# A change to a kernel

A Trainium2 kernel in Tile for eight cores. Each change is traced through the code before it is run; then its result is given, and at the end why.

## The inputs

From the reference program:

~~~python
D_MODEL = 1024
BATCH = 1
SEQ = 2048
DEPTH = 1
GRID_W = 64
NA_HEADS = 8
NA_HEAD_DIM = 64
NA_WIDTH = NA_HEADS * NA_HEAD_DIM
NA_ROWS = 8
NA_COLS = 16
RET_HEADS = 4
RET_QK_DIM = 64
RET_V_DIM = 2 * RET_QK_DIM
RET_QK_WIDTH = RET_HEADS * RET_QK_DIM
RET_V_WIDTH = RET_HEADS * RET_V_DIM
RET_CHUNK = 128
ROPE_BASE = 10000.0
MIX_WIDTH = NA_WIDTH + RET_V_WIDTH
IN_WIDTH = 3 * NA_WIDTH + 2 * RET_QK_WIDTH + 2 * RET_V_WIDTH
D_FF = 4 * D_MODEL
EPS = 1e-6
NEG = -1e30
kernel_name = 'hybrid_natten_retention_encoder'
F32 = jnp.float32
_drawn_inputs = setup_float32
def setup_float32(seed: int = 0) -> dict:
    key = jax.random.key(0)
    ks = jax.random.split(key, 12)
    base_decay = -(5.0 + jnp.arange(RET_HEADS, dtype=F32)) * float(np.log(2.0))
    x = jax.random.normal(ks[0], (BATCH, SEQ, D_MODEL), F32)
    w_in = jax.random.normal(ks[1], (DEPTH, D_MODEL, IN_WIDTH), F32) * D_MODEL ** -0.5
    w_out = jax.random.normal(ks[2], (DEPTH, MIX_WIDTH, D_MODEL), F32) * MIX_WIDTH ** -0.5
    na_rpb = jax.random.normal(ks[3], (DEPTH, NA_HEADS, 2 * NA_ROWS - 1, 2 * NA_COLS - 1), F32) * 0.02
    ret_decay_fwd = base_decay[None] + 0.05 * jax.random.normal(ks[4], (DEPTH, RET_HEADS), F32)
    ret_decay_bwd = base_decay[None] + 0.05 * jax.random.normal(ks[5], (DEPTH, RET_HEADS), F32)
    ret_norm_gain = 1.0 + 0.02 * jax.random.normal(ks[6], (DEPTH, RET_V_WIDTH), F32)
    norm_mix = 1.0 + 0.02 * jax.random.normal(ks[7], (DEPTH, D_MODEL), F32)
    norm_mlp = 1.0 + 0.02 * jax.random.normal(ks[8], (DEPTH, D_MODEL), F32)
    w_up = jax.random.normal(ks[9], (DEPTH, D_MODEL, D_FF), F32) * D_MODEL ** -0.5
    w_down = jax.random.normal(ks[10], (DEPTH, D_FF, D_MODEL), F32) * D_FF ** -0.5
    norm_final = 1.0 + 0.02 * jax.random.normal(ks[11], (D_MODEL,), F32)
    return {'x': x, 'w_in': w_in, 'w_out': w_out, 'na_rpb': na_rpb,
            'ret_decay_fwd': ret_decay_fwd, 'ret_decay_bwd': ret_decay_bwd,
            'ret_norm_gain': ret_norm_gain, 'norm_mix': norm_mix, 'norm_mlp': norm_mlp,
            'w_up': w_up, 'w_down': w_down, 'norm_final': norm_final}
def setup_float32(seed=0):
    import zlib
    import numpy as np
    out = dict(_drawn_inputs(seed))
    spreads = {}
    factors = {'na_rpb': 45.176,
     'ret_norm_gain': 6.505,
     'norm_mix': 3.152,
     'norm_mlp': 10.913,
     'norm_final': 7.988}
    for name, (base, spread) in spreads.items():
        noise = np.random.default_rng([zlib.crc32(name.encode()), seed]).standard_normal(out[name].shape)
        drawn = base * np.exp(spread * noise) if base else spread * noise
        out[name] = __import__('jax').numpy.asarray(drawn.astype(out[name].dtype))
    for name, factor in factors.items():
        out[name] = (out[name] * factor).astype(out[name].dtype)
    return out
def setup_inputs():
    return {k: jnp.asarray(v).astype(jnp.bfloat16) for k, v in setup_float32(0).items()}
~~~

## The kernel

This version passes the check below. Parts that the changes do not touch are left out, as marked.

~~~python
import numpy as np
import ml_dtypes
import concourse.bass as bass
import concourse.tile as tile
from concourse import mybir
from concourse.libnrt import (PhysicalAddress, get_dma_mask_from_physical,
                               logical_to_physical_core_id)
F32 = mybir.dt.float32
BF16 = mybir.dt.bfloat16
ALU = mybir.AluOpType
ACTF = mybir.ActivationFunctionType
GROUPS = [list(range(8))]
NEG = -1e30
EPS = 1e-6
PADF, TW, HW_ = 32, 40, 672
def input_shard_spec():
    return {"x": (None, ("core_a", "core_b", "hbm"), None)}
def _consts():
    bf = ml_dtypes.bfloat16
    eye = np.eye(128, dtype=np.float32)
    flip = eye.reshape(4, 32, 128)[:, ::-1].reshape(128, 128)
    ident = np.concatenate([eye, flip], 1).astype(bf)
# ... lines 23 to 55 left out
    cst = np.concatenate([ri_, rj_, cols], 1).astype(np.float32)
# ... lines 57 to 81 left out
NENG = 8
def kernel(tc, ins, outs):
# ... lines 84 to 89 left out
    cst_d = nc.inline_tensor(cst_np, name="cstc")
    percore_d = nc.inline_tensor(percore_np, name="percorec")
    pid = nc.partition_id()
    POOL = mybir.EngineType.Pool
    cache = {}
    from contextlib import ExitStack
    with ExitStack() as es:
        cp = es.enter_context(tc.tile_pool(name="cp", bufs=1))
        wp = es.enter_context(tc.tile_pool(name="wp", bufs=7))
        psA = es.enter_context(tc.tile_pool(name="psA", bufs=4, space=bass.MemoryType.PSUM))
        psB = es.enter_context(tc.tile_pool(name="psB", bufs=2, space=bass.MemoryType.PSUM))
        psC = es.enter_context(tc.tile_pool(name="psC", bufs=2, space=bass.MemoryType.PSUM))
        dp = es.enter_context(tc.tile_pool(name="dp", bufs=1, space=bass.MemoryType.DRAM))
        es.enter_context(tc.manual_schedule())
        ees = es.enter_context(ExitStack())
        ep = ees.enter_context(tc.tile_pool(name="ep", bufs=1))
        wk = ees.enter_context(tc.tile_pool(name="wk", bufs=2))
        KEEP = {"gmf", "ident", "gmix", "xt", "fing", "junk", "mT", "epst", "wo"}
        def T(shape, dt, name):
            return (cp if name in KEEP else ep).tile(shape, dt, name=name)
        def PS(pool, tag, cols=512, dt=F32):
            return pool.tile([128, cols], dt, name=tag, tag=tag)
        nc.scalar.preload_act_table_set("natural_log_exp_and_others")
        xt = T([128, 2, 1024], BF16, "xt")
        xv = x[0].rearrange("(t p) d -> p t d", p=128)
        nc.sync.dma_start(out=xt[:, 0, :], in_=xv[:, 0, :])
        nc.scalar.dma_start(out=xt[:, 1, :], in_=xv[:, 1, :])
        wv = w_in[0].rearrange("(k p) n -> p k n", p=128)
        def wtile():
            return wp.tile([128, 8, 512], BF16, name="wch", tag="wch")
        identt = T([128, 256], BF16, "ident")
        nc.sync.dma_start(out=identt[:], in_=ident_d[:])
        ident, flip = identt[:, 0:128], identt[:, 128:256]
        gmix = T([128, 16], BF16, "gmix")
        gmf = T([128, 8], F32, "gmf")
        nc.scalar.dma_start(out=gmix[:, 0:8], in_=ins["norm_mix"][0].rearrange("(k p) -> p k", p=128))
        w_g = {}
        for g in (1, 2, 0, 3, 4, 5):
            w_g[g] = wtile()
        for hh in range(2):
            nc.sync.dma_start(out=w_g[1][:, :, hh * 256:(hh + 1) * 256], in_=wv[:, :, 512 + hh * 256:512 + (hh + 1) * 256])
        for g in (2, 0):
            nc.sync.dma_start(out=w_g[g][:], in_=wv[:, :, g * 512:(g + 1) * 512])
        epst = T([128, 1], F32, "epst")
        rps = T([8, HW_], BF16, "rps")
        nc.vector.memset(rps[:], 0.0)
        nc.vector.memset(epst[:], EPS)
        nc.gpsimd.dma_start(
            out=rps[:, PADF:PADF + 600].rearrange("h (r c) -> h r c", c=TW)[:, :, 0:31],
            in_=ins["na_rpb"][0])
        z12 = T([128, 12], BF16, "z12")
        nc.gpsimd.dma_start(out=z12[:, 0:4], in_=ins["ret_decay_fwd"][0:1, :].broadcast_to([128, 4]))
        nc.gpsimd.dma_start(out=z12[:, 4:8], in_=ins["ret_decay_bwd"][0:1, :].broadcast_to([128, 4]))
        rpd = dp.tile([8, HW_], BF16, name="rpd")
        nc.gpsimd.dma_start(out=rpd[:], in_=rps[:])
        cst = T([128, 272], F32, "cst")
        nc.gpsimd.dma_start(out=cst[:], in_=cst_d[:])
        pcs = T([128, 272], F32, "pcs")
        nc.gpsimd.dma_start(out=pcs[:], in_=percore_d[bass.ds(pid, 1), :, :].rearrange("o p f -> (o p) f"))
        qz = T([128, 2, 4, 2, 128], BF16, "qz")
        nc.gpsimd.memset(qz[:], 0.0)
        qpad = T([128, 2, 2, 2, 128], BF16, "qpad")
        nc.gpsimd.memset(qpad[:], 0.0)
        kwin = T([128, 3, 4, 256], BF16, "kwin")
        vw = T([120, 2, 4, 512], BF16, "vw")
        sall = T([128, 8, 512], BF16, "sall")
# ... lines 156 to 159 left out
        for ri in range(4):
            base = rpd[:]
            src = bass.AP(tensor=base.tensor, offset=base.offset + PADF + (3 - ri) * TW + 15 - 8 - 31,
                          ap=[[1, 32], [HW_, 8], [1, 488]])
            nc.gpsimd.dma_start(out=brw[ri * 32:(ri + 1) * 32, :, :], in_=src)
        mask = T([128, 2, 480], BF16, "mask")
        nc.gpsimd.dma_start(out=mask[:], in_=mask_d[bass.ds(pid, 1), :, :, :].rearrange("o p h f -> (o p) h f"))
        bias = T([128, 2, 8, 480], BF16, "bias")
        hT = T([128, 8, 256], BF16, "hT")
        ss = T([128, 2], F32, "ss")
# ... lines 170 to 172 left out
        def transpose_1024(src, dst, t, goff, split=False):
            for h2 in range(2):
                pt = PS(psC, "pt", 512, BF16)
                for k in range(4):
                    c0 = (4 * h2 + k) * 128
                    nc.tensor.transpose(pt[:, k * 128:(k + 1) * 128], src[:, c0:c0 + 128], ident[:])
                if split and h2 == 1:
                    for k in range(4):
                        nc.scalar.activation(out=dst[:, 4 + k, t * 128:(t + 1) * 128], in_=pt[:, k * 128:(k + 1) * 128], func=ACTF.Copy,
                                             scale=gmf[:, 4 + k:5 + k])
                    continue
                ks = slice(4 * h2, 4 * h2 + 4)
                nc.vector.tensor_tensor(out=dst[:, ks, t * 128:(t + 1) * 128], in0=pt[:].rearrange("p (k c) -> p k c", k=4),
                                        in1=gmix[:, goff + 4 * h2:goff + 4 * h2 + 4].unsqueeze(2).broadcast_to([128, 4, 128]), op=ALU.mult)
        for t in range(2):
            nc.scalar.activation(out=junk[:], in_=xt[:, t, :], func=ACTF.Square, accum_out=ss[:, t:t + 1])
            nc.scalar.activation(out=rstd[:, t:t + 1], in_=ss[:, t:t + 1], func=ACTF.Ln, scale=1.0 / 1024, bias=epst[:])
            nc.scalar.activation(out=rstd[:, t:t + 1], in_=rstd[:, t:t + 1], func=ACTF.Exp, scale=-0.5)
            nc.vector.tensor_scalar(out=xs[:, t, :], in0=xt[:, t, :], scalar1=rstd[:, t:t + 1], scalar2=None, op0=ALU.mult)
        nc.vector.tensor_copy(out=gmf[:], in_=gmix[:, 0:8])
        for t in range(2):
            transpose_1024(xs[:, t, :], hT, t, 0, split=True)
        lg = T([128, 12], F32, "lg")
        nc.vector.tensor_copy(out=z12[0:64, 8:12], in_=z12[0:64, 0:4])
        nc.vector.tensor_copy(out=z12[64:128, 8:12], in_=z12[64:128, 4:8])
        nc.scalar.activation(out=lg[:], in_=z12[:], func=ACTF.Exp)
        nc.scalar.activation(out=lg[:], in_=lg[:], func=ACTF.Ln, scale=-1.0, bias=1.0)
        xz = T([128, 2, 4, 2], F32, "xz")
        for kind in range(2):
            for d in range(2):
                j = kind * 2 + d
                nc.vector.tensor_scalar(out=xz[:, kind, :, d], in0=lg[:, 4 * d:4 * d + 4], scalar1=cst[:, 256 + j:257 + j],
                                        scalar2=None, op0=ALU.mult)
        a01 = T([128, 2, 4], F32, "a01")
        for j in range(2):
            nc.vector.tensor_scalar(out=a01[:, j, :], in0=lg[:, 8:12], scalar1=cst[:, 260 + j:261 + j], scalar2=None, op0=ALU.mult)
        wst = T([128, 4, 8], F32, "wst")
        nc.vector.tensor_tensor(out=wst[:], in0=pcs[:, 256:264].unsqueeze(1).broadcast_to([128, 4, 8]),
                                in1=lg[:, 8:12].unsqueeze(2).broadcast_to([128, 4, 8]), op=ALU.mult)
        nc.scalar.activation(out=xz[:], in_=xz[:], func=ACTF.Exp)
        nc.scalar.activation(out=a01[:], in_=a01[:], func=ACTF.Exp)
        nc.scalar.activation(out=wst[:], in_=wst[:], func=ACTF.Exp)
        nc.vector.tensor_tensor(out=wst[:], in0=wst[:], in1=pcs[:, 264:272].unsqueeze(1).broadcast_to([128, 4, 8]), op=ALU.mult)
        dmat = T([128, 4, 128], F32, "dmat")
        for h in range(4):
            tmpd = wk.tile([128, 128], F32, name="tmpd")
            nc.vector.tensor_scalar(out=tmpd[:], in0=cst[:, 128:256], scalar1=lg[:, 4 + h:5 + h], scalar2=None, op0=ALU.mult)
            nc.vector.scalar_tensor_tensor(out=dmat[:, h, :], in0=cst[:, 0:128], scalar=lg[:, h:h + 1], in1=tmpd[:],
                                           op0=ALU.mult, op1=ALU.add)
        def featmajor(g, f2):
            pa = PS(psA, "pa")
            for fi in range(2):
                f = f2 * 2 + fi
                for k in range(8):
                    nc.tensor.matmul(pa[:, fi * 256:(fi + 1) * 256], lhsT=w_g[g][:, k, f * 128:(f + 1) * 128], rhs=hT[:, k, :],
                                     start=(k == 0), stop=(k == 7))
            return pa
        def tokmajor(g, t):
            pa = PS(psA, "pa")
            for k in range(8):
                nc.tensor.matmul(pa[:], lhsT=hT[:, k, t * 128:(t + 1) * 128], rhs=w_g[g][:, k, :], start=(k == 0), stop=(k == 7))
            return pa
        for f2 in range(2):
            pa = featmajor(1, f2)
            nc.scalar.copy(out=kwin[:, 1, f2 * 2:f2 * 2 + 2, :], in_=pa[:].rearrange("p (a c) -> p a c", a=2))
        for arm in tc.SwitchCoreId([POOL], n=512):
# ... lines 239 to 241 left out
            cc.remote_dma_fused([bass.RemoteDMATransfer(
                dma_engine_mask=msk, srcs=[kwin[:, 1]],
                dsts=[bass.Dst(kwin[:, 2], rid=pv_.rid, pnc=pv_.pnc, write_sem=ksem.sem),
                      bass.Dst(kwin[:, 0], rid=nx_.rid, pnc=nx_.pnc, write_sem=ksem.sem)])])
        nc.gpsimd.memset(w_g[3][:, 0, 0:1], 0.0)
        nc.sync.dma_start(out=w_g[3][:], in_=wv[:, :, 3 * 512:4 * 512])
        vt = T([128, 2, 512], BF16, "vt")
        for t in range(2):
            pa = tokmajor(2, t)
            nc.scalar.copy(out=vt[:, t, :], in_=pa[:])
        for arm in tc.SwitchCoreId([POOL], n=512):
            rank, pas, msk = _chip_info(cache, arm)
            pieces = []
            for lr in range(4):
                for hf in range(2):
                    src = vt[(lr % 2) * 64 + 24 * hf:(lr % 2) * 64 + 24 * hf + 40, lr // 2, :]
                    dsts = []
                    for slot, pa_ in ((2, pas[(rank - 1) % 8]), (1, pas[rank]), (0, pas[(rank + 1) % 8])):
                        k = slot * 4 + lr
                        dsts.append(bass.Dst(vw[(k % 3) * 40:(k % 3) * 40 + 40, hf, k // 3, :], rid=pa_.rid, pnc=pa_.pnc, write_sem=vsem.sem))
                    pieces.append(([bass.Src(src)], dsts))
            cc.remote_dma_fused([bass.RemoteDMATransfer(dma_engine_mask=msk, pieces=pieces)])
        for g in (4, 5):
            nc.gpsimd.memset(w_g[g][:, 0, 0:1], 0.0)
            nc.sync.dma_start(out=w_g[g][:], in_=wv[:, :, g * 512:(g + 1) * 512])
        nc.scalar.activation(out=dmat[:], in_=dmat[:], func=ACTF.Exp)
        diag = T([128, 32, 128], BF16, "diag")
        def mkdiag(lo, hi):
            nc.gpsimd.tensor_tensor(out=diag[:, lo:hi], in0=ident.unsqueeze(1).broadcast_to([128, hi - lo, 128]),
                                    in1=wst[:].rearrange("p h s -> p (h s)")[:, lo:hi].unsqueeze(2).broadcast_to([128, hi - lo, 128]), op=ALU.mult)
        mkdiag(0, 8)
        cc.wait_inc(ksem, 2 * NENG, acquire=[kwin[:, 0], kwin[:, 2]])
        cc.wait_inc(vsem, 3 * NENG, acquire=[vw[:]])
        mkdiag(8, 32)
        for hf in range(2):
            nc.vector.tensor_tensor(out=bias[:, hf], in0=brw[:, :, 8 - 8 * hf:488 - 8 * hf],
                                    in1=mask[:, hf].unsqueeze(1).broadcast_to([128, 8, 480]), op=ALU.add)
        for f2 in range(2):
            pa = featmajor(0, f2)
            for par in range(2):
                for fi in range(2):
                    s = slice(par * 64, par * 64 + 64)
                    o = qz[s, par, f2 * 2 + fi].rearrange("p h (r c) -> p h r c", r=4)
                    i_ = pa[s, fi * 256:(fi + 1) * 256].rearrange("p (r h c) -> p h r c", r=4, h=2)[:, :, :, ::-1]
                    if par == 0:
                        nc.scalar.activation(out=o, in_=i_, func=ACTF.Copy, scale=0.125)
                    else:
                        nc.vector.tensor_scalar(out=o, in0=i_, scalar1=0.125, scalar2=None, op0=ALU.mult)
        qkr = T([128, 2, 2, 4, 64], BF16, "qkr")
        qx = T([128, 2, 4, 2, 64], BF16, "qx")
        kz = T([128, 2, 4, 2, 64], BF16, "kz")
        rope = pcs[:, 0:256].rearrange("p (t q c d) -> p t q c d", t=2, q=2, c=2)
        raw = T([128, 2, 2, 4, 2, 32], F32, "raw")
        def tokmajor_steps(g, t):
            pa = PS(psA, "pa")
            for k in range(8):
                nc.tensor.matmul(pa[:], lhsT=hT[:, k, t * 128:(t + 1) * 128], rhs=w_g[g][:, k, :], start=(k == 0), stop=(k == 7))
                if k % 2 == 1 and k < 7:
                    yield 520
            return pa
        def f_rqk(t):
            pa = yield from tokmajor_steps(3, t)
            nc.scalar.copy(out=raw[:, t].rearrange("p q h c d -> p (q h c d)"), in_=pa[:])
            yield 520
        def rope_part(eng, kind, dst):
            m = T([128, 4, 2, 4, 32], F32, f"ropem{kind}")
            cosb = rope[:, :, kind, 0, :].unsqueeze(2).broadcast_to([128, 2, 4, 32])
            sinb = rope[:, :, kind, 1, :].unsqueeze(2).broadcast_to([128, 2, 4, 32])
            x1, x2 = raw[:, :, kind, :, 0, :], raw[:, :, kind, :, 1, :]
            eng.tensor_tensor(out=m[:, 0], in0=x1, in1=cosb, op=ALU.mult)
            eng.tensor_tensor(out=m[:, 1], in0=x2, in1=sinb, op=ALU.mult)
            yield 0
            eng.tensor_tensor(out=m[:, 2], in0=x1, in1=sinb, op=ALU.mult)
            eng.tensor_tensor(out=m[:, 3], in0=x2, in1=cosb, op=ALU.mult)
            yield 0
            qv = qkr[:, kind].rearrange("p t h (c d) -> p t h c d", c=2)
            eng.tensor_tensor(out=qv[:, :, :, 0, :], in0=m[:, 0], in1=m[:, 1], op=ALU.subtract)
            eng.tensor_tensor(out=qv[:, :, :, 1, :], in0=m[:, 2], in1=m[:, 3], op=ALU.add)
            yield 0
            for t in range(2):
                eng.tensor_tensor(
                    out=dst[:, t], in0=qkr[:, kind, t].unsqueeze(2).broadcast_to([128, 4, 2, 64]),
                    in1=xz[:, kind].unsqueeze(3).broadcast_to([128, 4, 2, 64]), op=ALU.mult)
                yield 0
        rv = T([128, 2, 512], BF16, "rv")
        def f_rv(t):
            pa = yield from tokmajor_steps(4, t)
            nc.scalar.copy(out=rv[:, t, :], in_=pa[:])
            yield 520
# ... lines 331 to 334 left out
        def f_states():
            pks = []
            for t in range(2):
                pk = PS(psA, "pa")
                for h in range(4):
                    nc.tensor.matmul(pk[:, h * 128:(h + 1) * 128], lhsT=kz[:, t, h].rearrange("p d e -> p (d e)"),
                                     rhs=rv[:, t, h * 128:(h + 1) * 128], start=True, stop=True)
                pks.append(pk)
            for h in range(4):
                hs = slice(h * 128, (h + 1) * 128)
                tmpk = wk.tile([128, 128], F32, name="tmpk")
                nc.scalar.activation(out=tmpk[:], in_=pks[0][:, hs], func=ACTF.Copy, scale=a01[:, 0, h:h + 1])
                nc.vector.scalar_tensor_tensor(out=ssend[:, h, :], in0=pks[1][:, hs], scalar=a01[:, 1, h:h + 1], in1=tmpk[:],
                                               op0=ALU.mult, op1=ALU.add)
            i1 = cc.remote_dma_broadcast_einops(sall[:], ssend[:].rearrange("p h e -> p (h e)"), remote_sem=ssem, repeat="R p f -> S p R f")
            for g in range(2):
                wt = wtile()
                nc.gpsimd.memset(wt[:, 0, 0:1], 0.0)
                nc.sync.dma_start(out=wt[:], in_=wov[:, :, g * 512:(g + 1) * 512])
                wo.append(wt)
            for t in range(2):
                nc.scalar.activation(out=kvm[:, t, :], in_=pks[1 - t][:], func=ACTF.Copy, scale=cst[:, 263 - t:264 - t])
            cc.wait_inc(ssem, i1, acquire=[sall[:]])
            yield 520
        gate = T([128, 2, 512], BF16, "gate")
        retg = T([128, 4], BF16, "retg")
        def f_gate(t):
            pa = yield from tokmajor_steps(5, t)
            th = wk.tile([128, 512], F32, name="th")
            nc.scalar.activation(out=th[:], in_=pa[:], func=ACTF.Exp, scale=-1.0)
            nc.vector.tensor_scalar(out=th[:], in0=th[:], scalar1=1e18, scalar2=None, op0=ALU.min)
            yield 520
            nc.scalar.activation(out=th[:], in_=th[:], func=ACTF.Ln, bias=1.0)
            nc.scalar.activation(out=th[:], in_=th[:], func=ACTF.Exp, scale=-1.0)
            nc.vector.tensor_tensor(out=gate[:, t, :], in0=pa[:], in1=th[:], op=ALU.mult)
            yield 0
        kTr = T([128, 2, 2, 128], BF16, "kTr")
        qxT = T([128, 2, 4, 128], BF16, "qxT")
        at = T([128, 2, 4, 128], BF16, "at")
        def f_intra(t):
            pt = PS(psC, "pt", 512, BF16)
            for j in range(4):
                nc.tensor.transpose(pt[:, j * 128:(j + 1) * 128],
                                    qkr[:, j // 2, t, 2 * (j % 2):2 * (j % 2) + 2, :].rearrange("p a d -> p (a d)"), ident[:])
            ptv = pt[:, 0:256].rearrange("p (a c) -> p a c", a=2)
            for par in range(2):
                s = slice(par * 64, par * 64 + 64)
                nc.scalar.copy(out=qpad[s, t, :, par, :], in_=ptv[s])
            nc.vector.tensor_copy(out=kTr[:, t].rearrange("p a c -> p (a c)"), in_=pt[:, 256:512])
            yield 400
            pt = PS(psC, "pt", 512, BF16)
            for h in range(4):
                nc.tensor.transpose(pt[:, h * 128:(h + 1) * 128], qx[:, t, h].rearrange("p a d -> p (a d)"), ident[:])
            nc.scalar.copy(out=qxT[:, t].rearrange("p a c -> p (a c)"), in_=pt[:])
            yield 400
            s_ps = PS(psA, "pa")
            for h in range(4):
                nc.tensor.matmul(s_ps[:, h * 128:(h + 1) * 128], lhsT=kTr[:, t, h // 2, :], rhs=qpad[:, t, h // 2, h % 2, :], start=True, stop=True)
            nc.vector.tensor_tensor(out=at[:, t].rearrange("p a c -> p (a c)"), in0=s_ps[:], in1=dmat[:].rearrange("p a c -> p (a c)"), op=ALU.mult)
            yield 400
        st = T([128, 2, 4, 128], BF16, "st")
        def f_combine():
            pst = PS(psA, "pa")
            for h in range(4):
                hs = slice(h * 128, (h + 1) * 128)
                for s in range(8):
                    nc.tensor.matmul(pst[:, hs], lhsT=diag[:, h * 8 + s, :], rhs=sall[:, s, hs], start=(s == 0), stop=(s == 7))
                for t in range(2):
                    nc.vector.scalar_tensor_tensor(out=st[:, t, h, :], in0=pst[:, hs], scalar=a01[:, 1 - t, h:h + 1], in1=kvm[:, t, hs],
                                                   op0=ALU.mult, op1=ALU.add)
                yield 600
        mixr = T([128, 2, 512], BF16, "mixr")
        def f_retout(t):
            po = PS(psA, "pa")
            for h in range(4):
                hs = slice(h * 128, (h + 1) * 128)
                nc.tensor.matmul(po[:, hs], lhsT=at[:, t, h, :], rhs=rv[:, t, hs], start=True, stop=False)
                nc.tensor.matmul(po[:, hs], lhsT=qxT[:, t, h, :], rhs=st[:, t, h, :], start=False, stop=True)
            yield 600
            bs = wk.tile([128, 4, 6], F32, name="bs")
            ba = wk.tile([128, 4, 2], F32, name="ba")
            for h in range(4):
                nc.vector.bn_stats(out=bs[:, h, :], in_=po[:, h * 128:(h + 1) * 128])
                nc.vector.bn_aggr(out=ba[:, h, :], in_=bs[:, h, :])
            rst = wk.tile([128, 4], F32, name="rst")
            nc.scalar.activation(out=rst[:], in_=ba[:, :, 1], func=ACTF.Ln, bias=epst[:])
            nc.scalar.activation(out=rst[:], in_=rst[:], func=ACTF.Exp, scale=-0.5)
            nmu = wk.tile([128, 4], F32, name="nmu")
            nc.vector.scalar_tensor_tensor(out=nmu[:], in0=ba[:, :, 0], scalar=-1.0, in1=rst[:], op0=ALU.mult, op1=ALU.mult)
            yield 300
            yr = wk.tile([128, 512], BF16, name="yr")
            for h in range(4):
                hs = slice(h * 128, (h + 1) * 128)
                if h % 2 == 0:
                    nc.scalar.activation(out=yr[:, hs], in_=po[:, hs], func=ACTF.Identity, scale=rst[:, h:h + 1], bias=nmu[:, h:h + 1])
                else:
                    nc.vector.tensor_scalar(out=yr[:, hs], in0=po[:, hs], scalar1=rst[:, h:h + 1], scalar2=nmu[:, h:h + 1], op0=ALU.mult, op1=ALU.add)
            nc.vector.tensor_tensor(out=mixr[:, t, :], in0=yr[:], in1=gate[:, t, :], op=ALU.mult)
            yield 300
        def f_mTr(t):
            pt = PS(psC, "pt", 512, BF16)
            for j in range(4):
                nc.tensor.transpose(pt[:, j * 128:(j + 1) * 128], mixr[:, t, j * 128:(j + 1) * 128], ident[:])
            nc.vector.tensor_tensor(out=mT[:, 4:8, t * 128:(t + 1) * 128], in0=pt[:].rearrange("p (j c) -> p j c", j=4),
                                    in1=retg[:].unsqueeze(2).broadcast_to([128, 4, 128]), op=ALU.mult)
            yield 400
        def all_fillers():
            yield from f_rqk(0)
            yield from f_rqk(1)
            for _ in rope_part(nc.gpsimd, 0, qx):
                pass
            rk = rope_part(nc.vector, 1, kz)
            for g in (f_rv(0), f_rv(1)):
                for cost in g:
                    next(rk, None)
                    yield cost
            for _ in rk:
                pass
            yield from f_states()
            for g in (f_gate(0), f_gate(1), f_intra(0), f_intra(1), f_combine()):
                yield from g
            a, b = f_retout(0), f_retout(1)
            yield next(a)
            yield next(b)
            for g in (a, b):
                yield from g
            yield from f_mTr(0)
            yield from f_mTr(1)
        mixn = T([128, 2, 512], BF16, "mixn")
        mT = T([128, 8, 256], BF16, "mT")
        rsum = T([128, 2, 8], F32, "rsum")
        rrec = T([128, 2, 8], F32, "rrec")
        S, P, PV = {}, {}, {}
        def na_scores(i):
            hf, h = divmod(i, 8)
            S[i] = PS(psB, "ps", 480)
            nc.tensor.matmul(S[i][:].rearrange("p (j r c) -> p j r c", j=3, r=4), lhsT=qz[:, h % 2, h // 2, hf, :],
                             rhs=kwin[:, :, h // 2, :].rearrange("p j (r c) -> p j r c", r=4)[:, :, :, 24 * hf:24 * hf + 40],
                             start=True, stop=True)
        def na_softmax(i):
            hf, h = divmod(i, 8)
            sn = wk.tile([128, 480], F32, name="sn")
            nm = wk.tile([128, 1], F32, name="nm")
            nc.vector.tensor_tensor_reduce(out=sn[:], in0=S[i][:], in1=bias[:, hf, h, :], scale=-1.0, scalar=3e38,
                                           op0=ALU.add, op1=ALU.min, accum_out=nm[:])
            P[i] = wk.tile([128, 480], BF16, name="p")
            nc.scalar.activation(out=P[i][:], in_=sn[:], func=ACTF.Exp, scale=-1.0, bias=nm[:], accum_out=rsum[:, hf, h:h + 1])
        def na_transpose(i):
            pt = PS(psC, "pt", 512, BF16)
            for b in range(4):
                nc.tensor.transpose(pt[0:120, b * 128:(b + 1) * 128], P[i][:, b * 120:(b + 1) * 120], ident[:])
            P[i] = wk.tile([120, 512], BF16, name="pT")
            if i % 2 == 0:
                nc.vector.tensor_copy(out=P[i][:], in_=pt[0:120, :])
            else:
                nc.scalar.copy(out=P[i][:], in_=pt[0:120, :])
        def na_pv(i):
            hf, h = divmod(i, 8)
            if h == 0:
                PV[hf] = PS(psA, "pa")
            for b in range(4):
                nc.tensor.matmul(PV[hf][:, h * 64:(h + 1) * 64], lhsT=P[i][:, b * 128:(b + 1) * 128], rhs=vw[:, hf, b, h * 64:(h + 1) * 64],
                                 start=(b == 0), stop=(b == 3))
            if h == 7:
                nc.vector.reciprocal(out=rrec[:, hf], in_=rsum[:, hf])
                nc.vector.tensor_tensor(out=mixn[:, hf].rearrange("p (h d) -> p h d", h=8), in0=PV[hf][:].rearrange("p (h d) -> p h d", h=8),
                                        in1=rrec[:, hf].unsqueeze(2).broadcast_to([128, 8, 64]), op=ALU.mult)
        def na_mT(hf):
            pt = PS(psC, "pt", 512, BF16)
            for j in range(4):
                nc.tensor.transpose(pt[:, j * 128:(j + 1) * 128], mixn[:, hf, j * 128:(j + 1) * 128], flip[:])
            nc.scalar.copy(out=mT[:, 0:4, :].rearrange("p j (r h c) -> p (j r) h c", r=4, h=2)[:, :, hf, :],
                           in_=pt[:].rearrange("p (j r c) -> p (j r) c", j=4, r=4))
        work = all_fillers()
        QUOTA = 1050
        def fill(q):
            got = 0
            while got < q:
                cost = next(work, None)
                if cost is None:
                    return
                got += cost
        nc.scalar.dma_start(out=gmix[:, 8:16], in_=ins["norm_mlp"][0].rearrange("(k p) -> p k", p=128))
        nc.scalar.dma_start(out=retg[:], in_=ins["ret_norm_gain"][0].rearrange("(h p) -> p h", p=128))
        fing = T([128, 1024], BF16, "fing")
        nc.scalar.dma_start(out=fing[:], in_=ins["norm_final"][:].unsqueeze(0).broadcast_to([128, 1024]))
        na_scores(0)
        for i in range(18):
            if i + 1 < 16:
                na_scores(i + 1)
            if i < 16:
                na_softmax(i)
            fill(QUOTA)
            if 1 <= i <= 16:
                na_transpose(i - 1)
            if 2 <= i:
                na_pv(i - 2)
            if i == 11:
                na_mT(0)
        na_mT(1)
        fill(1e9)
        ces.close()
        ees.close()
        ep = es.enter_context(tc.tile_pool(name="lp", bufs=1, reuse_waits="tile"))
        wk = es.enter_context(tc.tile_pool(name="lwk", bufs=2, reuse_waits="tile"))
        wuv = w_up[0].rearrange("(k p) n -> p k n", p=128)
        wu = []
        for g in range(8):
            wt = wtile()
            nc.sync.dma_start(out=wt[:], in_=wuv[:, :, g * 512:(g + 1) * 512])
            wu.append(wt)
        wdv = w_down[0].rearrange("(g k p) n -> g p k n", p=128, k=4)
        wd = []
        for g in range(8):
            wt = ep.tile([128, 4, 1024], BF16, name=f"wd{g}")
            nc.sync.dma_start(out=wt[:], in_=wdv[g])
            wd.append(wt)
        x1 = T([128, 2, 1024], BF16, "x1")
        h2T = T([128, 8, 256], BF16, "h2T")
# ... lines 554 to 556 left out
        ybuf = dp.tile([2, 2, 8, 128, 512], BF16, name="ybuf")
        def outproj(t, g):
            pa = PS(psA, "pa")
            for k in range(8):
                nc.tensor.matmul(pa[:], lhsT=mT[:, k, t * 128:(t + 1) * 128], rhs=wo[g][:, k, :], start=(k == 0), stop=(k == 7))
            nc.vector.tensor_tensor(out=x1[:, t, g * 512:(g + 1) * 512], in0=pa[:], in1=xt[:, t, g * 512:(g + 1) * 512], op=ALU.add)
        def stats2(t):
            nc.scalar.activation(out=junk[:], in_=x1[:, t, :], func=ACTF.Square, accum_out=ss2[:, t:t + 1])
            nc.vector.tensor_scalar(out=r2[:, t:t + 1], in0=ss2[:, t:t + 1], scalar1=1.0 / 1024, scalar2=EPS, op0=ALU.mult, op1=ALU.add)
            nc.vector.reciprocal(out=r2[:, t:t + 1], in_=r2[:, t:t + 1])
# ... lines 567 to 571 left out
        def up_part(pu, f, fi, c0, c1):
            for k in range(8):
                nc.tensor.matmul(pu[:, fi * 256 + c0:fi * 256 + c1], lhsT=wu[f // 4][:, k, (f % 4) * 128:(f % 4 + 1) * 128],
                                 rhs=h2T[:, k, c0:c1], start=(k == 0), stop=(k == 7))
        def up_evac(pu, f2):
            ur = wk.tile([128, 512], BF16, name="ur")
            nc.scalar.activation(out=ur[:], in_=pu[:], func=ACTF.Relu)
            nc.vector.tensor_tensor(out=uT[:, f2 * 2:f2 * 2 + 2, :].rearrange("p a c -> p (a c)"), in0=ur[:], in1=ur[:], op=ALU.mult)
# ... lines 580 to 627 left out
~~~

## The check

Each version is built for the chip and then run in the instruction-level simulator with its race detector on. The run must end, and the outputs must be finite and agree with the reference within bounds. A version can fail by a data race, a semaphore race, a deadlock, NaN or inf, wrong values, a read of memory that it has not written, or a refusal by the build. The simulator fills memory that was never written with NaN and refuses most reads of bytes that still belong to an earlier tile. Tile gives a tile its slot at its first write; tiles of one tag take their slots in the order in which the code first writes them, while other ready work may be reordered; a deadlock over slots is found when the kernel is built. The race detector takes semaphore waits and drains, with what follows from them, as order. Queue order serves between TensorE's matmuls and transposes, except in the row-tile case below; on another engine it does not order a compute instruction's write after an earlier compute instruction's read, whatever the distance. It also counts as data races, when nothing orders them, two engines on one PSUM bank and 32-partition quadrant, reads included; two matmuls from different row tiles of one tiling mode into one bank and quadrant; and two Pool instructions in which different Q7 cores both read or both write the same 16 partitions, the cores being counted from each operand's start partition. A wait on an engine's compute instruction covers its earlier compute instructions. Most reads of SBUF or PSUM bytes last written under another tensor's name are refused, padding included.

## Change 1, to the kernel above

~~~diff
--- before.py
+++ after.py
@@ -128,8 +128,6 @@
             w_g[g] = wtile()
         for hh in range(2):
             nc.sync.dma_start(out=w_g[1][:, :, hh * 256:(hh + 1) * 256], in_=wv[:, :, 512 + hh * 256:512 + (hh + 1) * 256])
-        for g in (2, 0):
-            nc.sync.dma_start(out=w_g[g][:], in_=wv[:, :, g * 512:(g + 1) * 512])
         epst = T([128, 1], F32, "epst")
         rps = T([8, HW_], BF16, "rps")
         nc.vector.memset(rps[:], 0.0)
@@ -137,19 +135,21 @@
         nc.gpsimd.dma_start(
             out=rps[:, PADF:PADF + 600].rearrange("h (r c) -> h r c", c=TW)[:, :, 0:31],
             in_=ins["na_rpb"][0])
+        cst = T([128, 272], F32, "cst")
+        nc.gpsimd.dma_start(out=cst[:], in_=cst_d[:])
+        rpd = dp.tile([8, HW_], BF16, name="rpd")
+        nc.gpsimd.dma_start(out=rpd[:], in_=rps[:])
+        for g in (2, 0):
+            nc.gpsimd.memset(w_g[g][:, 0, 0:1], 0.0)
+            nc.sync.dma_start(out=w_g[g][:], in_=wv[:, :, g * 512:(g + 1) * 512])
         z12 = T([128, 12], BF16, "z12")
         nc.gpsimd.dma_start(out=z12[:, 0:4], in_=ins["ret_decay_fwd"][0:1, :].broadcast_to([128, 4]))
         nc.gpsimd.dma_start(out=z12[:, 4:8], in_=ins["ret_decay_bwd"][0:1, :].broadcast_to([128, 4]))
-        rpd = dp.tile([8, HW_], BF16, name="rpd")
-        nc.gpsimd.dma_start(out=rpd[:], in_=rps[:])
-        cst = T([128, 272], F32, "cst")
-        nc.gpsimd.dma_start(out=cst[:], in_=cst_d[:])
         pcs = T([128, 272], F32, "pcs")
         nc.gpsimd.dma_start(out=pcs[:], in_=percore_d[bass.ds(pid, 1), :, :].rearrange("o p f -> (o p) f"))
         qz = T([128, 2, 4, 2, 128], BF16, "qz")
         nc.gpsimd.memset(qz[:], 0.0)
         qpad = T([128, 2, 2, 2, 128], BF16, "qpad")
-        nc.gpsimd.memset(qpad[:], 0.0)
         kwin = T([128, 3, 4, 256], BF16, "kwin")
         vw = T([120, 2, 4, 512], BF16, "vw")
         sall = T([128, 8, 512], BF16, "sall")
@@ -192,33 +192,6 @@
         nc.vector.tensor_copy(out=gmf[:], in_=gmix[:, 0:8])
         for t in range(2):
             transpose_1024(xs[:, t, :], hT, t, 0, split=True)
-        lg = T([128, 12], F32, "lg")
-        nc.vector.tensor_copy(out=z12[0:64, 8:12], in_=z12[0:64, 0:4])
-        nc.vector.tensor_copy(out=z12[64:128, 8:12], in_=z12[64:128, 4:8])
-        nc.scalar.activation(out=lg[:], in_=z12[:], func=ACTF.Exp)
-        nc.scalar.activation(out=lg[:], in_=lg[:], func=ACTF.Ln, scale=-1.0, bias=1.0)
-        xz = T([128, 2, 4, 2], F32, "xz")
-        for kind in range(2):
-            for d in range(2):
-                j = kind * 2 + d
-                nc.vector.tensor_scalar(out=xz[:, kind, :, d], in0=lg[:, 4 * d:4 * d + 4], scalar1=cst[:, 256 + j:257 + j],
-                                        scalar2=None, op0=ALU.mult)
-        a01 = T([128, 2, 4], F32, "a01")
-        for j in range(2):
-            nc.vector.tensor_scalar(out=a01[:, j, :], in0=lg[:, 8:12], scalar1=cst[:, 260 + j:261 + j], scalar2=None, op0=ALU.mult)
-        wst = T([128, 4, 8], F32, "wst")
-        nc.vector.tensor_tensor(out=wst[:], in0=pcs[:, 256:264].unsqueeze(1).broadcast_to([128, 4, 8]),
-                                in1=lg[:, 8:12].unsqueeze(2).broadcast_to([128, 4, 8]), op=ALU.mult)
-        nc.scalar.activation(out=xz[:], in_=xz[:], func=ACTF.Exp)
-        nc.scalar.activation(out=a01[:], in_=a01[:], func=ACTF.Exp)
-        nc.scalar.activation(out=wst[:], in_=wst[:], func=ACTF.Exp)
-        nc.vector.tensor_tensor(out=wst[:], in0=wst[:], in1=pcs[:, 264:272].unsqueeze(1).broadcast_to([128, 4, 8]), op=ALU.mult)
-        dmat = T([128, 4, 128], F32, "dmat")
-        for h in range(4):
-            tmpd = wk.tile([128, 128], F32, name="tmpd")
-            nc.vector.tensor_scalar(out=tmpd[:], in0=cst[:, 128:256], scalar1=lg[:, 4 + h:5 + h], scalar2=None, op0=ALU.mult)
-            nc.vector.scalar_tensor_tensor(out=dmat[:, h, :], in0=cst[:, 0:128], scalar=lg[:, h:h + 1], in1=tmpd[:],
-                                           op0=ALU.mult, op1=ALU.add)
         def featmajor(g, f2):
             pa = PS(psA, "pa")
             for fi in range(2):
@@ -261,6 +234,33 @@
                         dsts.append(bass.Dst(vw[(k % 3) * 40:(k % 3) * 40 + 40, hf, k // 3, :], rid=pa_.rid, pnc=pa_.pnc, write_sem=vsem.sem))
                     pieces.append(([bass.Src(src)], dsts))
             cc.remote_dma_fused([bass.RemoteDMATransfer(dma_engine_mask=msk, pieces=pieces)])
+        lg = T([128, 12], F32, "lg")
+        nc.vector.tensor_copy(out=z12[0:64, 8:12], in_=z12[0:64, 0:4])
+        nc.vector.tensor_copy(out=z12[64:128, 8:12], in_=z12[64:128, 4:8])
+        nc.scalar.activation(out=lg[:], in_=z12[:], func=ACTF.Exp)
+        nc.scalar.activation(out=lg[:], in_=lg[:], func=ACTF.Ln, scale=-1.0, bias=1.0)
+        xz = T([128, 2, 4, 2], F32, "xz")
+        for kind in range(2):
+            for d in range(2):
+                j = kind * 2 + d
+                nc.vector.tensor_scalar(out=xz[:, kind, :, d], in0=lg[:, 4 * d:4 * d + 4], scalar1=cst[:, 256 + j:257 + j],
+                                        scalar2=None, op0=ALU.mult)
+        a01 = T([128, 2, 4], F32, "a01")
+        for j in range(2):
+            nc.vector.tensor_scalar(out=a01[:, j, :], in0=lg[:, 8:12], scalar1=cst[:, 260 + j:261 + j], scalar2=None, op0=ALU.mult)
+        wst = T([128, 4, 8], F32, "wst")
+        nc.vector.tensor_tensor(out=wst[:], in0=pcs[:, 256:264].unsqueeze(1).broadcast_to([128, 4, 8]),
+                                in1=lg[:, 8:12].unsqueeze(2).broadcast_to([128, 4, 8]), op=ALU.mult)
+        nc.scalar.activation(out=xz[:], in_=xz[:], func=ACTF.Exp)
+        nc.scalar.activation(out=a01[:], in_=a01[:], func=ACTF.Exp)
+        nc.scalar.activation(out=wst[:], in_=wst[:], func=ACTF.Exp)
+        nc.vector.tensor_tensor(out=wst[:], in0=wst[:], in1=pcs[:, 264:272].unsqueeze(1).broadcast_to([128, 4, 8]), op=ALU.mult)
+        dmat = T([128, 4, 128], F32, "dmat")
+        for h in range(4):
+            tmpd = wk.tile([128, 128], F32, name="tmpd")
+            nc.vector.tensor_scalar(out=tmpd[:], in0=cst[:, 128:256], scalar1=lg[:, 4 + h:5 + h], scalar2=None, op0=ALU.mult)
+            nc.vector.scalar_tensor_tensor(out=dmat[:, h, :], in0=cst[:, 0:128], scalar=lg[:, h:h + 1], in1=tmpd[:],
+                                           op0=ALU.mult, op1=ALU.add)
         for g in (4, 5):
             nc.gpsimd.memset(w_g[g][:, 0, 0:1], 0.0)
             nc.sync.dma_start(out=w_g[g][:], in_=wv[:, :, g * 512:(g + 1) * 512])
@@ -269,6 +269,7 @@
         def mkdiag(lo, hi):
             nc.gpsimd.tensor_tensor(out=diag[:, lo:hi], in0=ident.unsqueeze(1).broadcast_to([128, hi - lo, 128]),
                                     in1=wst[:].rearrange("p h s -> p (h s)")[:, lo:hi].unsqueeze(2).broadcast_to([128, hi - lo, 128]), op=ALU.mult)
+        nc.gpsimd.memset(qpad[:], 0.0)
         mkdiag(0, 8)
         cc.wait_inc(ksem, 2 * NENG, acquire=[kwin[:, 0], kwin[:, 2]])
         cc.wait_inc(vsem, 3 * NENG, acquire=[vw[:]])
@@ -283,10 +284,7 @@
                     s = slice(par * 64, par * 64 + 64)
                     o = qz[s, par, f2 * 2 + fi].rearrange("p h (r c) -> p h r c", r=4)
                     i_ = pa[s, fi * 256:(fi + 1) * 256].rearrange("p (r h c) -> p h r c", r=4, h=2)[:, :, :, ::-1]
-                    if par == 0:
-                        nc.scalar.activation(out=o, in_=i_, func=ACTF.Copy, scale=0.125)
-                    else:
-                        nc.vector.tensor_scalar(out=o, in0=i_, scalar1=0.125, scalar2=None, op0=ALU.mult)
+                    nc.scalar.activation(out=o, in_=i_, func=ACTF.Copy, scale=0.125)
         qkr = T([128, 2, 2, 4, 64], BF16, "qkr")
         qx = T([128, 2, 4, 2, 64], BF16, "qx")
         kz = T([128, 2, 4, 2, 64], BF16, "kz")
@@ -362,16 +360,19 @@
             pa = yield from tokmajor_steps(5, t)
             th = wk.tile([128, 512], F32, name="th")
             nc.scalar.activation(out=th[:], in_=pa[:], func=ACTF.Exp, scale=-1.0)
+            side.append(s_gate(t, pa, th))
+            yield 520
+        def s_gate(t, pa, th):
             nc.vector.tensor_scalar(out=th[:], in0=th[:], scalar1=1e18, scalar2=None, op0=ALU.min)
-            yield 520
             nc.scalar.activation(out=th[:], in_=th[:], func=ACTF.Ln, bias=1.0)
             nc.scalar.activation(out=th[:], in_=th[:], func=ACTF.Exp, scale=-1.0)
+            yield
             nc.vector.tensor_tensor(out=gate[:, t, :], in0=pa[:], in1=th[:], op=ALU.mult)
-            yield 0
+            yield
         kTr = T([128, 2, 2, 128], BF16, "kTr")
         qxT = T([128, 2, 4, 128], BF16, "qxT")
         at = T([128, 2, 4, 128], BF16, "at")
-        def f_intra(t):
+        def s_intra(t):
             pt = PS(psC, "pt", 512, BF16)
             for j in range(4):
                 nc.tensor.transpose(pt[:, j * 128:(j + 1) * 128],
@@ -381,17 +382,17 @@
                 s = slice(par * 64, par * 64 + 64)
                 nc.scalar.copy(out=qpad[s, t, :, par, :], in_=ptv[s])
             nc.vector.tensor_copy(out=kTr[:, t].rearrange("p a c -> p (a c)"), in_=pt[:, 256:512])
-            yield 400
+            yield
             pt = PS(psC, "pt", 512, BF16)
             for h in range(4):
                 nc.tensor.transpose(pt[:, h * 128:(h + 1) * 128], qx[:, t, h].rearrange("p a d -> p (a d)"), ident[:])
             nc.scalar.copy(out=qxT[:, t].rearrange("p a c -> p (a c)"), in_=pt[:])
-            yield 400
+            yield
             s_ps = PS(psA, "pa")
             for h in range(4):
                 nc.tensor.matmul(s_ps[:, h * 128:(h + 1) * 128], lhsT=kTr[:, t, h // 2, :], rhs=qpad[:, t, h // 2, h % 2, :], start=True, stop=True)
             nc.vector.tensor_tensor(out=at[:, t].rearrange("p a c -> p (a c)"), in0=s_ps[:], in1=dmat[:].rearrange("p a c -> p (a c)"), op=ALU.mult)
-            yield 400
+            yield
         st = T([128, 2, 4, 128], BF16, "st")
         def f_combine():
             pst = PS(psA, "pa")
@@ -404,62 +405,63 @@
                                                    op0=ALU.mult, op1=ALU.add)
                 yield 600
         mixr = T([128, 2, 512], BF16, "mixr")
-        def f_retout(t):
+        def s_retout(t):
             po = PS(psA, "pa")
             for h in range(4):
                 hs = slice(h * 128, (h + 1) * 128)
                 nc.tensor.matmul(po[:, hs], lhsT=at[:, t, h, :], rhs=rv[:, t, hs], start=True, stop=False)
                 nc.tensor.matmul(po[:, hs], lhsT=qxT[:, t, h, :], rhs=st[:, t, h, :], start=False, stop=True)
-            yield 600
+            yield
             bs = wk.tile([128, 4, 6], F32, name="bs")
             ba = wk.tile([128, 4, 2], F32, name="ba")
             for h in range(4):
                 nc.vector.bn_stats(out=bs[:, h, :], in_=po[:, h * 128:(h + 1) * 128])
+            for h in range(4):
                 nc.vector.bn_aggr(out=ba[:, h, :], in_=bs[:, h, :])
             rst = wk.tile([128, 4], F32, name="rst")
             nc.scalar.activation(out=rst[:], in_=ba[:, :, 1], func=ACTF.Ln, bias=epst[:])
             nc.scalar.activation(out=rst[:], in_=rst[:], func=ACTF.Exp, scale=-0.5)
-            nmu = wk.tile([128, 4], F32, name="nmu")
-            nc.vector.scalar_tensor_tensor(out=nmu[:], in0=ba[:, :, 0], scalar=-1.0, in1=rst[:], op0=ALU.mult, op1=ALU.mult)
-            yield 300
+            yield
             yr = wk.tile([128, 512], BF16, name="yr")
             for h in range(4):
                 hs = slice(h * 128, (h + 1) * 128)
-                if h % 2 == 0:
-                    nc.scalar.activation(out=yr[:, hs], in_=po[:, hs], func=ACTF.Identity, scale=rst[:, h:h + 1], bias=nmu[:, h:h + 1])
-                else:
-                    nc.vector.tensor_scalar(out=yr[:, hs], in0=po[:, hs], scalar1=rst[:, h:h + 1], scalar2=nmu[:, h:h + 1], op0=ALU.mult, op1=ALU.add)
+                nc.vector.tensor_scalar(out=yr[:, hs], in0=po[:, hs], scalar1=ba[:, h, 0:1], scalar2=rst[:, h:h + 1], op0=ALU.subtract, op1=ALU.mult)
             nc.vector.tensor_tensor(out=mixr[:, t, :], in0=yr[:], in1=gate[:, t, :], op=ALU.mult)
-            yield 300
-        def f_mTr(t):
+            yield
             pt = PS(psC, "pt", 512, BF16)
             for j in range(4):
                 nc.tensor.transpose(pt[:, j * 128:(j + 1) * 128], mixr[:, t, j * 128:(j + 1) * 128], ident[:])
-            nc.vector.tensor_tensor(out=mT[:, 4:8, t * 128:(t + 1) * 128], in0=pt[:].rearrange("p (j c) -> p j c", j=4),
-                                    in1=retg[:].unsqueeze(2).broadcast_to([128, 4, 128]), op=ALU.mult)
-            yield 400
+            for j in range(4):
+                nc.scalar.activation(out=mT[:, 4 + j, t * 128:(t + 1) * 128], in_=pt[:, j * 128:(j + 1) * 128], func=ACTF.Copy, scale=retgf[:, j:j + 1])
+            yield
+        side = []
         def all_fillers():
             yield from f_rqk(0)
             yield from f_rqk(1)
             for _ in rope_part(nc.gpsimd, 0, qx):
                 pass
             rk = rope_part(nc.vector, 1, kz)
-            for g in (f_rv(0), f_rv(1)):
-                for cost in g:
-                    next(rk, None)
-                    yield cost
+            side.append(rk)
+            yield from f_rv(0)
+            yield from f_rv(1)
             for _ in rk:
                 pass
             yield from f_states()
-            for g in (f_gate(0), f_gate(1), f_intra(0), f_intra(1), f_combine()):
-                yield from g
-            a, b = f_retout(0), f_retout(1)
-            yield next(a)
-            yield next(b)
-            for g in (a, b):
-                yield from g
-            yield from f_mTr(0)
-            yield from f_mTr(1)
+            yield from f_gate(0)
+            i0, i1 = s_intra(0), s_intra(1)
+            side.append(i0)
+            yield from f_gate(1)
+            side.append(i1)
+            yield 1500
+            yield 1500
+            yield from f_combine()
+            for g in (i0, i1):
+                for _ in g:
+                    pass
+            side.append(s_retout(0))
+            yield 1000
+            side.append(s_retout(1))
+            yield 1000
         mixn = T([128, 2, 512], BF16, "mixn")
         mT = T([128, 8, 256], BF16, "mT")
         rsum = T([128, 2, 8], F32, "rsum")
@@ -507,6 +509,10 @@
                            in_=pt[:].rearrange("p (j r c) -> p (j r) c", j=4, r=4))
         work = all_fillers()
         QUOTA = 1050
+        def sides():
+            for g in list(side):
+                if next(g, "end") == "end":
+                    side.remove(g)
         def fill(q):
             got = 0
             while got < q:
@@ -518,21 +524,27 @@
         nc.scalar.dma_start(out=retg[:], in_=ins["ret_norm_gain"][0].rearrange("(h p) -> p h", p=128))
         fing = T([128, 1024], BF16, "fing")
         nc.scalar.dma_start(out=fing[:], in_=ins["norm_final"][:].unsqueeze(0).broadcast_to([128, 1024]))
+        retgf = T([128, 4], F32, "retgf")
+        nc.vector.tensor_copy(out=retgf[:], in_=retg[:])
         na_scores(0)
-        for i in range(18):
+        for i in range(24):
             if i + 1 < 16:
                 na_scores(i + 1)
             if i < 16:
                 na_softmax(i)
+            sides()
             fill(QUOTA)
             if 1 <= i <= 16:
                 na_transpose(i - 1)
-            if 2 <= i:
+            if 2 <= i < 18:
                 na_pv(i - 2)
             if i == 11:
                 na_mT(0)
-        na_mT(1)
+            if i == 18:
+                na_mT(1)
         fill(1e9)
+        while side:
+            sides()
         ces.close()
         ees.close()
         ep = es.enter_context(tc.tile_pool(name="lp", bufs=1, reuse_waits="tile"))
~~~

### Trace

1. Hunks in order.
 - Loads: the DMAs for `w_g[2]` and `w_g[0]` move below the `rps`, `cst` and `rpd` DMAs and gain a one-column Pool memset. `rpd` and `cst` move up, and the early `qpad` memset is deleted.
 - The block from `lg` to `dmat` moves from after `transpose_1024` to after the `vt` send.
 - The `qpad` memset returns before `mkdiag(0, 8)`.
 - The `qz` copies all go to ScalarE.
 - `f_gate` is split (`s_gate`); `s_intra` and `s_retout` become side generators; `nmu` goes; the `mT` scaling moves to ScalarE with `retgf`.
 - `sides()` and the 24-trip loop are new, and the body of `all_fillers` is rewritten.
 - Tags touched include `wch`, `pa` (4 banks), `pt` (2), `th`, `bs`, `ba`, `rst`, `yr`.

2. Weights. `nc.gpsimd.memset(w_g[g][:, 0, 0:1], 0.0)` is each tile's first write, and the sync DMA then overwrites the whole tile. Does that overlap race? Tile records write-after-write on the same tile, so the DMA waits for the memset. First-write order stays 1, 2, 0, 3, 4, 5, then two `wo` tiles against 7 slots. The eighth needs one free slot, and `w_g[1]` has its last read in `featmajor(1, 1)`, long before. No slot cycle arises. The memsets start at partition 0, as the neighbouring Pool operands do, so each Q7 core keeps its own partitions.

3. Moved decay block. Which reads could come before its writes? `xz`, `a01`, `wst` and `dmat` are read outside the block at the `dmat` Exp, `mkdiag`, `rope_part`, `f_states`, `s_intra` and `f_combine`, all below the new position; `lg` is read only inside it. Its own inputs `z12`, `cst` and `pcs` are loaded higher up. Pool reaches `mkdiag(0, 8)` waiting on `wst`, which needs VectorE and ScalarE work behind the `vt` copies. Those copies wait on PE and weight DMAs, and Pool's memsets ahead of those DMAs and both remote sends precede this wait on Pool. No cycle follows.

4. `qpad`. The memset now precedes `mkdiag(0, 8)`. First other writer: `nc.scalar.copy(out=qpad[s, t, :, par, :], ...)` in `s_intra`, during the loop, a tracked dependency on Pool. The off-parity halves hold zeros before the matmul reads them. Closed.

5. `qz`. ScalarE takes `pa[s]` with `s` at 0:64 and 64:128, input and output starting on the same partition. Copy with scale 0.125 equals the removed multiply. Both parities now read one PSUM bank from one engine. Legal.

6. Schedule by hand. A fill stops at 1050, so 520, 1040, 1560: three 520 yields per trip.
 - i=0: rqk0's first three. i=1: rqk0 copied, rqk1 starts. i=2: rqk1 copied, `rk` appended, rv0 starts; then `PV[0]` is written.
 - i=3 to 5: `sides()` runs `rk` steps 1 to 3. At i=5 rv1 ends, `rk` is drained, `f_states` runs, gate0 starts.
 - i=6: gate0's Exp, `s_gate(0)` appended. i=7: its first step; the fill appends `i0` and starts gate1.
 - i=8: gate0's multiply and `i0` step 1; the fill appends `s_gate(1)` and `i1` (520 + 1500).
 - i=9: `i0` step 2, `s_gate(1)` step 1, `i1` step 1; another 1500.
 - i=10: `i0` step 3, gate1's multiply, `i1` step 2; combine heads 0 and 1. i=11: `i1` step 3; heads 2 and 3.
 - i=12: intras drained, both `s_retout` appended (1000 + 1000). i=13 to 16: their four steps. i=17: removed.

7. Do the side steps read unwritten data? `kz` is complete before `f_states` because `for _ in rk` drains it. `at`, `qxT` and `st` are complete by i=11; `s_retout` first reads them at i=13. `gate[:, 0]` is written at i=8 and `gate[:, 1]` at i=10, read at i=15. `retgf` is written before the loop by a VectorE copy of the loaded `retg`, under its own name. `mT` is bound before the generators run. No read precedes its writer.

8. Can `pa` run out of its 4 banks, now that gate banks live longer? Live tiles in code order:
 - i=5: `PV[0]`, `pk0`, `pk1` make 3; both pk are read out within `f_states`.
 - i=7: `PV[0]`, gate0, gate1 make 3. gate0 ends at i=8, `PV[0]` at i=9.
 - i=10: gate1 with `s_ps` make 2, then `pst` and `PV[1]`.
 - i=11: `pst`, `PV[1]`, `s_ps` make 3.
 - i=13 to 15: `PV[1]`, `po0`, `po1` make 3.
 The peak is three; slots come from a free pool, so a long-lived `PV` holds up no other bank. No first write waits on a later read.

9. Other tags. `pt` is filled and emptied inside one step everywhere, so 2 slots suffice. `th` has two tiles in all. `bs`, `ba`, `rst` and `yr` have two each, one per `s_retout`, in 2 buffers. Space: `nmu` leaves and a [128, 4] F32 `retgf` arrives, no meaningful growth.

10. PSUM sharing. `po` is now read by VectorE alone after its matmuls. The gate bank is read by ScalarE Exp, then by VectorE after `th`, which follows that Exp through Ln and Exp. In `s_intra`, ScalarE and VectorE both read `pt`, and `pst` is read while PE fills other heads; the Trainium skill counts even read against read on one bank and quadrant as a collision. Tile's same-bank tracking within a tensor serialises such pairs. Each head's accumulation group closes before the next `start`, so clearing the bits harms only finished data.

11. Values. Old: `po * rst - mean * rst`; new: subtract `ba[:, h, 0:1]`, multiply by `rst[:, h:h + 1]`, the same quantity, both scalars F32. The skill wants two pointer scalars to share a dtype, which they do. `mT[:, 4 + j]` scaled by `retgf[:, j:j + 1]` matches the former broadcast of `retg` per feature `j * 128 + p`. ScalarE writes it to SBUF, legal.

12. Loop end. `2 <= i < 18` runs `na_pv` 0 to 15. `PV[1]` is normalised at i=17 and `na_mT(1)` follows at i=18, after `mixn[:, 1]`. `fill(1e9)` finds the generator ended; `while side` finds it empty. `next(g, "end")` on the drained `rk`, `i0` and `i1` only removes them, and `list(side)` guards the iteration. All side work precedes `ees.close()` and the rebinding of `ep` and `wk`.

13. Remote traffic. `sall`, `kwin` and `vw` keep their sends, counts and waits, and no increment is added. `_chip_info` and the unseen semaphore setup are left out, and the diff does not alter them.

14. Weighing. No fault was found. The riskiest new access is the gate bank held across trips until `in0=pa[:], in1=th[:]` in `s_gate`; the count of at most three live `pa` banks closes it, with `at` and `gate` complete before `s_retout`'s reads close behind. The forecast is a pass, with the remaining risk in unseen lines.

Verdict before the run: it passes the check (chance of passing: 88 in 100).

### Result

The version passed the check.

## Why change 1 passed

A near version read memory that it had not written, or went out of bounds:

~~~text
concourse.bass_interp.WorkerFailure: Worker process crashed during simulation: 1 (exit code 1), 2 (exit code 1), 3 (exit code 1), 5 (exit code 1), 6 (exit code 1), 8 (exit code 1)
Worker 1 raised RuntimeError: Attempt to read data for sbuf tensor kz_1396 (id: 47) accessed memory that's uninitialized
(The other workers' errors are in this exception's `raised`, and on stderr.)
~~~

From that version to this one:

~~~diff
--- before.py
+++ after.py
@@ -441,15 +441,22 @@
             for _ in rope_part(nc.gpsimd, 0, qx):
                 pass
-            side.append(rope_part(nc.vector, 1, kz))
+            rk = rope_part(nc.vector, 1, kz)
+            side.append(rk)
             yield from f_rv(0)
             yield from f_rv(1)
+            for _ in rk:
+                pass
             yield from f_states()
             yield from f_gate(0)
-            side.append(s_intra(0))
+            i0, i1 = s_intra(0), s_intra(1)
+            side.append(i0)
             yield from f_gate(1)
-            side.append(s_intra(1))
+            side.append(i1)
             yield 1500
             yield 1500
             yield from f_combine()
+            for g in (i0, i1):
+                for _ in g:
+                    pass
             side.append(s_retout(0))
             yield 1000
~~~

The weak point is `kz`. `rope_part(nc.vector, 1, kz)` is now a side generator that moves one step per `sides()` call, while its reader, `f_states()`, is paced by costs in `fill`. Each group's `tokmajor_steps` plus copy yields 520 four times, and a fill of 1050 takes three, so `rk` is appended in trip 2 and `f_states` is emitted in trip 5. By then `sides()` has run `rk` three times (trips 3, 4, 5). `dst[:, t]` is written only in its fourth and fifth steps. `for _ in rk: pass` emits both before `yield from f_states()`, so the matmuls with `lhsT=kz[:, t, h]` follow every write in code order and Tile orders them.

The near version lacks that drain. Its `f_states` matmuls come first and nothing has written `kz`; the message names it: `kz_1396`, "accessed memory that's uninitialized". Of the differing lines only the `rk` drain acts on `kz`. The `i0`/`i1` drain finds both generators already ended in this schedule.

The rule comes from the code and the message: Tile orders a read only after writes emitted before it, and the simulator refuses most reads of unwritten bytes, a matmul's `lhsT` among them.

On a chip. No chip run of this version is shown, and a pass in the simulator leaves that open.

The trace in hindsight. The forecast was right, and step 7 gave the deciding line: `kz` is complete "because `for _ in rk` drains it", with step 6 putting `f_states` in trip 5 after three side steps. Step 14 ranked the gate bank as riskiest; the near run failed on `kz`, which step 7 had closed for this version.

False: step 12, "`next(g, "end")` on the drained `rk`, `i0` and `i1` only removes them". That holds for `rk` alone, in trip 6. `i0` ends by itself in `sides()` in trip 11 and `i1` in trip 12, before that trip's fill, so step 6's "intras drained" drains nothing.

Also false is step 10's "harms only finished data": by the PSUM page a `start` matmul clears the written-bits and not the data, so a finished head keeps its values and nothing is harmed. The other counts recompute, including three live `pa` banks. Step 13 rests partly on left-out lines. The pass settles, for the simulator, the slot and bank doubts.

To carry over. When work is moved into generators advanced once per loop trip, count the steps emitted before the first reader in code order, and look for a line that drains the rest before that reader.
